# A change to a kernel

A Trainium2 kernel in Tile. Each change is traced through the code before it is run; then its result is given, and at the end why.

## The inputs

From the reference program:

~~~python
D_MODEL = 1024
BATCH = 1
SEQ = 256
DEPTH = 2
PL_DIM = 256
EPS = 1e-6
A_WIDTH = 512
A_GROUPS = 8
CONV_W = 3
SB_HEADS = 8
SB_HEAD_DIM = 64
SB_WIDTH = SB_HEADS * SB_HEAD_DIM
Q_BLOCK = 128
IN_EVEN = 3 * A_WIDTH + 3 * SB_WIDTH
MIX_EVEN = A_WIDTH + SB_WIDTH
C_WIDTH = 2048
C_GROUPS = 8
C_GROUP_DIM = C_WIDTH // C_GROUPS
CHUNK = 128
N_GROUPS = 4
EXP_PER_GROUP = 8
N_EXPERTS = N_GROUPS * EXP_PER_GROUP
TOP_K = 2
D_EXPERT = 256
N_EVEN = (DEPTH + 1) // 2
N_ODD = DEPTH // 2
kernel_name = "hybrid_conv_stickbreak_gmlp_hmoe"
_drawn_inputs = setup_inputs
def setup_inputs(seed: int = 0) -> dict:
    key = jax.random.key(seed)
    ks = jax.random.split(key, 24)
    D = D_MODEL
    return {
        "x": _nrm(ks[0], (BATCH, SEQ, D), 1.0),
        "p": _nrm(ks[1], (DEPTH, BATCH, SEQ, PL_DIM), 1.0),
        "norm_mix": _gain(ks[2], (DEPTH, D)),
        "norm_ffn": _gain(ks[3], (DEPTH, D)),
        "norm_pl": _gain(ks[4], (DEPTH, D)),
        "final_norm": _gain(ks[5], (D,)),
        "w_in_even": _nrm(ks[6], (N_EVEN, D, IN_EVEN), D ** -0.5),
        "conv_w_even": _nrm(ks[7], (N_EVEN, CONV_W, A_WIDTH), CONV_W ** -0.5),
        "w_out_even": _nrm(ks[8], (N_EVEN, MIX_EVEN, D), MIX_EVEN ** -0.5),
        "w_in_odd": _nrm(ks[9], (N_ODD, D, 2 * C_WIDTH), D ** -0.5),
        "g_v_odd": _gain(ks[10], (N_ODD, C_WIDTH)),
        "w_s_odd": _nrm(ks[11], (N_ODD, C_GROUPS, CHUNK, CHUNK), CHUNK ** -0.5),
        "b_s_odd": 1.0 + _nrm(ks[12], (N_ODD, C_GROUPS, CHUNK), 0.02),
        "w_out_odd": _nrm(ks[13], (N_ODD, C_WIDTH, D), C_WIDTH ** -0.5),
        "router_c": _nrm(ks[14], (DEPTH, D, N_GROUPS), D ** -0.5),
        "router_c_b": _nrm(ks[15], (DEPTH, N_GROUPS), 0.01),
        "router_f": _nrm(ks[16], (DEPTH, D, N_EXPERTS), D ** -0.5),
        "router_f_b": _nrm(ks[17], (DEPTH, N_EXPERTS), 0.01),
        "moe_w1": _nrm(ks[18], (DEPTH, N_EXPERTS, D, D_EXPERT), D ** -0.5),
        "moe_w3": _nrm(ks[19], (DEPTH, N_EXPERTS, D, D_EXPERT), D ** -0.5),
        "moe_w2": _nrm(ks[20], (DEPTH, N_EXPERTS, D_EXPERT, D), D_EXPERT ** -0.5),
        "w_pe": _nrm(ks[21], (DEPTH, PL_DIM, D), PL_DIM ** -0.5),
        "w_pg": _nrm(ks[22], (DEPTH, D, D), D ** -0.5),
    }
def setup_inputs(seed=0):
    import zlib
    import numpy as np
    out = dict(_drawn_inputs(seed))
    spreads = {}
    factors = {'norm_pl': 34.405,
     'final_norm': 7.271,
     'g_v_odd': 25.588,
     'b_s_odd': 17.959,
     'router_c_b': 24.66,
     'router_f_b': 3.669}
    for name, (base, spread) in spreads.items():
        noise = np.random.default_rng([zlib.crc32(name.encode()), seed]).standard_normal(out[name].shape)
        drawn = base * np.exp(spread * noise) if base else spread * noise
        out[name] = __import__('jax').numpy.asarray(drawn.astype(out[name].dtype))
    for name, factor in factors.items():
        out[name] = (out[name] * factor).astype(out[name].dtype)
    return out
~~~

## The kernel

This version passes the check below. Parts that the changes do not touch are left out, as marked.

~~~python
from contextlib import ExitStack
import concourse.bass as bass
import concourse.tile as tile
from concourse import mybir
from concourse.bass import ds
F32 = mybir.dt.float32
F32R = mybir.dt.float32r
BF16 = mybir.dt.bfloat16
I32 = mybir.dt.int32
AF = mybir.ActivationFunctionType
ALU = mybir.AluOpType
AX = mybir.AxisListType
P = 128
T = 256
D = 1024
KD = 8
EPS = 1e-6
NG = 4
EPG = 8
NE = 32
DE = 256
# ... lines 22 to 33 stand in the diff
         router_c, router_c_b, router_f, router_f_b,
# ... lines 35 to 40 stand in the diff
    bigp = ctx.enter_context(tc.tile_pool(name="bigp", bufs=BIG_BUFS))
    ap_ = ctx.enter_context(tc.tile_pool(name="actp", bufs=2))
    sp_ = ctx.enter_context(tc.tile_pool(name="smallp", bufs=2))
    pp = ctx.enter_context(tc.tile_pool(name="pp", bufs=2, space=bass.MemoryType.PSUM))
    def f(a):
        return a.bitcast(F32)
    def psum(name, tag="mm", dt=F32):
        n = 1024 if tag == "y" else 512
        return pp.tile([P, n], dt, name=name, tag=tag)
    def big(name, shape, dt=F32):
        return bigp.tile(shape, dt, name=name, tag="big")
# ... lines 52 to 55 left out
    def act(name, shape, dt=F32):
        return ap_.tile(shape, dt, name=name, tag=act_tag.get(name, name))
    def small(name, shape, dt=F32):
        return sp_.tile(shape, dt, name=name, tag=name)
    loads, units = [], []
    pos = {"load": 0, "split": 0, "take": 0}
    raws = {}
    def add_load(srcs, b):
        loads.append((srcs, b))
        return len(loads) - 1
    def add_chunk(src, b, eng="a", parts=1):
# ... lines 67 to 75 left out
    def emit_loads(upto):
        while pos["load"] < min(upto, len(loads)):
            i = pos["load"]
            srcs, b = loads[i]
            raw = rawp.tile([P, 2048], F32, name="raw", tag="raw")
            rv = raw.rearrange("p (a b) -> p a b", b=b)
            for src, o in srcs:
                nc.sync.dma_start(rv[:, o:o + src.shape[1], :], src)
            raws[i] = rv
            pos["load"] += 1
    done = {}
    def emit_split(i):
        b, pieces, eng = units[i]
        emit_loads(max(pc[0] for pc in pieces) + 1)
        wh = whp.tile([P, 2048], F32R, name="wh", tag="wh", bufs=WH_BUFS)
        wl = whp.tile([P, 2048], F32R, name="wl", tag="wl", bufs=WL_BUFS)
        wh = wh.rearrange("p (a b) -> p a b", b=b)
        wl = wl.rearrange("p (a b) -> p a b", b=b)
        for li, rs, ds_, cs in pieces:
            src = raws[li][:, rs, :]
# ... lines 96 to 100 left out
        done[i] = (wh, wl)
    def take():
        i = pos["take"]
        pos["take"] += 1
# ... lines 105 to 112 stand in the diff
    def row_chunks(w, c0, **kw):
        v = w[:, c0:c0 + 512].rearrange("(k p) n -> p k n", p=P)
        for k0 in (0, 4):
            add_chunk(v[:, k0:k0 + 4, :], 512, **kw)
    def out_chunk(w, kt, **kw):
        add_chunk(w.rearrange("(k p) n -> p k n", p=P)[:, kt:kt + 2, :], D, **kw)
    def moe_units(li):
        def w13(w, e):
            return add_load([(w[li, e].rearrange("(p k) n -> p k n", k=KD), 0)], DE)
        def half(l1, l3, k0):
            s = slice(k0, k0 + 4)
# ... lines 124 to 129 stand in the diff
                half(l1, l3, 0)
# ... lines 131 to 155 stand in the diff
    for b in range(4):
        row_chunks(w_in_odd[0], 2048 + 512 * b)
# ... lines 158 to 165 stand in the diff
        nc.tensor.matmul(ps, xl, wh, start=False, stop=False)
        nc.tensor.matmul(ps, xh, wl, start=False, stop=stop)
    h = cp.tile([P, 2, D], F32, name="h")
    def gain(row, eng=None):
        g = cp.tile([P, D], F32, name="grow", tag="grow", bufs=GROW_BUFS)
        (eng or nc.gpsimd).dma_start(g, row.to_broadcast([P, D]))
        return g
    nc.sync.dma_start(h[:, 0], x[0, 0:P, :])
    g_mix0 = gain(norm_mix[0:1, :], nc.sync)
# ... lines 175 to 182 left out
    ident = cp.tile([P, P], F32, name="ident")
    nc.vector.tensor_scalar(ident, jp, 0.0, None, op0=ALU.is_equal)
# ... lines 185 to 202 left out
    slots = cp.tile([P, NG, P], F32, name="slots")
    nc.gpsimd.iota(slots, pattern=[[256, NG], [1, P]], base=0, channel_multiplier=0,
                   allow_small_or_imprecise_dtypes=True)
# ... lines 206 to 214 left out
    gv_c = 12
    def make_cols():
        tpc = psum("tpc", "tp")
        nc.tensor.transpose(tpc[:, 0:28], rows, ident[0:28, 0:28])
# ... lines 219 to 226 stand in the diff
        return wr, br
    class Norm:
        def __init__(self, g):
            self.ss = small("ss", [P, 2, 2])
# ... lines 231 to 252 stand in the diff
            rb = act("rbc", [P, T])
            nc.vector.tensor_copy(rb, ps[:, 0:T])
            return rb
    def rstd_of(a, b):
# ... lines 257 to 261 left out
    def turn(norm, tt, n, hi, lo):
        tp = psum("tp", "tp")
        for j in range(4):
            k = 4 * n + j
            nc.tensor.transpose(tp[:, j * P:(j + 1) * P], norm.hg[:, tt, k * P:(k + 1) * P], ident)
        tv = tp.rearrange("p (k t) -> p k t", t=P)
        dh = hi[:, 4 * n:4 * n + 4, tt * P:(tt + 1) * P]
        nc.scalar.copy(dh, tv)
        nc.vector.tensor_tensor(lo[:, 4 * n:4 * n + 4, tt * P:(tt + 1) * P], tv, f(dh),
                                op=ALU.subtract)
    def proj_cols(xH, xL):
        wh, wl = take()
        ps = psum("pc")
        for c in range(2):
            o = ps[:, c * T:(c + 1) * T]
            s = slice(c * P, (c + 1) * P)
            for k in range(KD):
                nc.tensor.matmul(o, wh[:, k, s], xH[:, k, :], start=(k == 0), stop=False)
                nc.tensor.matmul(o, wh[:, k, s], xL[:, k, :], start=False, stop=False)
                nc.tensor.matmul(o, wl[:, k, s], xH[:, k, :], start=False, stop=(k == KD - 1))
        return ps.rearrange("p (c t) -> p c t", t=T)
    def proj_rows(xH, xL, tag="mm"):
        pss = [psum("pr", tag) for _ in range(2)]
        for i in range(2):
            wh, wl = take()
            for tt in range(2):
                s = slice(tt * P, (tt + 1) * P)
                for k in range(4):
                    kk = 4 * i + k
# ... lines 291 to 297 stand in the diff
            for n in range(2):
                c = slice(n * 512, (n + 1) * 512)
# ... lines 300 to 313 stand in the diff
        xH = big("xTH", [P, KD, T], F32R)
# ... lines 315 to 322 stand in the diff
        ps = proj_cols(xH, xL)
        rb = norm.rows()
        nc.vector.scalar_tensor_tensor(qk[:, 0, 0:2, :], ps, 0.125, bt(rb), op0=ALU.mult,
                                       op1=ALU.mult)
        ps = proj_cols(xH, xL)
        nc.vector.scalar_tensor_tensor(qk[:, 0, 2:4, :], ps, 0.125, bt(rb), op0=ALU.mult,
                                       op1=ALU.mult)
        rb2 = act("rbc", [P, T])
        nc.vector.tensor_tensor(rb2, rb, rb, op=ALU.mult)
        for i in range(2):
# ... lines 333 to 338 stand in the diff
        yH = big("yH", [P, 8, T], F32R)
        yL = big("yL", [P, 8, T], F32R)
        zs, sps, aTs = {}, {}, {}
        def att_z(hp):
# ... lines 343 to 362 left out
        def att_sum(hp):
            z, sp = zs[hp], sps[hp]
            for i in range(2):
                nc.tensor.matmul(z[:, i, 0:256], negtri, sp[:, i, 0:256], start=False, stop=True,
                                 skip_group_check=True)
                nc.tensor.matmul(z[:, i, 128:256], negones, sp[:, i, 256:384], start=False,
                                 stop=True, skip_group_check=True)
                nc.tensor.matmul(z[:, i, 256:384], negtri, sp[:, i, 256:384], start=False,
                                 stop=True, skip_group_check=True)
            nc.scalar.activation(sp, z[:, :, 0:384], AF.Exp)
            aTs[hp] = sp
        def att_av(hp):
# ... lines 375 to 379 left out
                nc.tensor.matmul(yb[:, i, 128:256], v[:, 1, vs], aT[:, i, 256:384], start=False,
                                 stop=True, skip_group_check=True)
            for i in range(2):
                rr = slice(i * 64, (i + 1) * 64)
# ... lines 384 to 402 stand in the diff
            acc = act("hs", [P, 2, T])
            for c in range(2):
                j = 2 * i + c
                nc.vector.tensor_scalar(acc[:, c], zc[:, c, 0:T], cols[:, j:j + 1], None,
                                        op0=ALU.mult)
                for w in (1, 2):
                    nc.vector.scalar_tensor_tensor(acc[:, c], zc[:, c, w:T + w],
# ... lines 410 to 428 stand in the diff
        v = [big("v0", [P, 4, 512]), big("v1", [P, 4, 512])]
        ssp = small("ssp", [P, 2, 4])
        for b in range(4):
            pss = proj_rows(xH, xL)
            if b == 0:
# ... lines 434 to 439 stand in the diff
                sq = act("junk", [P, 512], BF16)
                nc.vector.scalar_tensor_tensor(sq, v[tt][:, b, :], 1.0 / 2048, v[tt][:, b, :],
                                               op0=ALU.mult, op1=ALU.mult,
                                               accum_out=ssp[:, tt, b:b + 1])
# ... lines 444 to 449 left out
        ss = small("ssv", [P, 2, 2])
        nc.vector.tensor_tensor(ss, ssp[:, :, 0:2], ssp[:, :, 2:4], op=ALU.add)
        rv = rstd_of(ss[:, :, 0], ss[:, :, 1])
        wms = big("wms", [P, 2, 8, P])
        for c in range(2):
# ... lines 455 to 460 stand in the diff
            for j in range(2):
                dt = 2 * i + j
                for c in range(2):
                    vs = slice((dt % 4) * P, (dt % 4) * P + P)
# ... lines 465 to 467 left out
            for j in range(2):
                dt = 2 * i + j
                bb = b_bc[:, i, :].unsqueeze(1).to_broadcast([P, 2, P])
                nc.vector.scalar_tensor_tensor(
                    gt[:, j, :].rearrange("p (c t) -> p c t", t=P),
                    gps[:, j, :].rearrange("p (c t) -> p c t", t=P),
                    cols[:, gv_c + dt:gv_c + 1 + dt], bb, op0=ALU.mult, op1=ALU.add)
            nc.vector.tensor_tensor(gt, gt, u, op=ALU.mult)
            yH = act("yH", [P, 2, T], F32R)
# ... lines 477 to 490 stand in the diff
        for tt in range(2):
            tp = psum("tp", "tp")
            for k in range(2):
                nc.tensor.transpose(tp[:, k * P:(k + 1) * P], ptok[:, tt, k::2], ident)
            tv = tp[:, 0:256].rearrange("p (k t) -> p k t", t=P)
            dh = pH[:, :, tt * P:(tt + 1) * P]
# ... lines 497 to 521 stand in the diff
        for tt in range(2):
            o = lps[:, tt * 64:tt * 64 + 36]
            for k in range(KD):
                nc.tensor.matmul(o, hT[:, k, tt * P:(tt + 1) * P], wr[:, k, :], start=(k == 0),
# ... lines 526 to 531 stand in the diff
            m = small(tagp + "m", [P, 2])
            nc.vector.tensor_reduce(m, vals, axis=AX.X, op=ALU.max)
            eq = small(tagp + "e", [P, 2, n])
            nc.vector.tensor_tensor(eq, vals, bc(m, n), op=ALU.is_equal)
# ... lines 536 to 546 left out
        rps = psum("rps", "mm")
# ... lines 548 to 553 left out
        nc.tensor.matmul(rps[:, 8:12], ones_b, Gb[:, 1, :], start=False, stop=True)
        rsel = small("rsel", [P, 2, NG])
        nc.vector.tensor_tensor(rsel, rps[:, 0:8].rearrange("p (a b) -> p a b", b=NG), G,
                                op=ALU.mult)
# ... lines 558 to 577 stand in the diff
            else:
                nc.scalar.copy(dh[:, k0:k0 + 4, :], pv)
# ... lines 580 to 591 stand in the diff
        zc = small("zcs", [P, 2])
        nc.vector.tensor_reduce(zc, ec, axis=AX.X, op=ALU.add)
        pr = small("pr", [P, 2, NG, EPG])
# ... lines 595 to 598 left out
        m1, E1 = first_max(lsel, EPG, "f1")
# ... lines 600 to 603 left out
        nc.vector.tensor_tensor(lsel, lsel, bc(m1, EPG), op=ALU.subtract)
# ... lines 605 to 612 left out
        nc.vector.tensor_tensor(lsel, lsel, bc(rz, EPG), op=ALU.mult)
        comb = cp.tile([P, 2, NG * EPG + 1], F32, name="comb", tag="comb")
        nc.vector.tensor_tensor(comb[:, :, 0:NE].rearrange("p a (g e) -> p a g e", e=EPG),
# ... lines 616 to 623 stand in the diff
        nc.vector.tensor_copy(cmi, cmax)
        nc.vector.tensor_tensor(rsel, gbase, G, op=ALU.mult)
        kov = small("kov", [P, 2])
        nc.vector.tensor_reduce(kov, rsel, axis=AX.X, op=ALU.add)
        nc.vector.scalar_tensor_tensor(kov, key, -128.0, kov, op0=ALU.add, op1=ALU.subtract)
        def slot_rows(S, gi, name):
            n = EPG if gi is not None else NE
            c0 = EPG * gi if gi is not None else 0
# ... lines 632 to 641 stand in the diff
            nc.scalar.copy(st, ps[:, 128:128 + T])
            return gt, st
        def scatter(st, oH, oL, tt, n):
            s = slice(tt * P, (tt + 1) * P)
            c = slice(n * 512, (n + 1) * 512)
            ps = psum("sc", "tp")
# ... lines 648 to 664 stand in the diff
            nc.scalar.activation(sl, hps[e][:, 0:DE], AF.Silu, scale=gts[:, EPG:EPG + 1])
            he = act("he", [P, DE])
            nc.vector.scalar_tensor_tensor(he, sl, gts[:, e % EPG:e % EPG + 1],
                                           hps[e][:, DE:2 * DE], op0=ALU.mult, op1=ALU.mult)
            return he
        def turn_hidden(he):
            tp = psum("htp", "tp")
            for j in range(2):
                nc.tensor.transpose(tp[:, j * P:(j + 1) * P], he[:, j::2], ident)
            gH = act("gH", [P, 2, P], F32R)
            gL = act("gL", [P, 2, P], F32R)
            tv = tp[:, 0:256].rearrange("p (j t) -> p j t", t=P)
# ... lines 677 to 683 stand in the diff
            wh, wl = take()
            for n in range(2):
                c = slice(n * 512, (n + 1) * 512)
# ... lines 687 to 710 stand in the diff
                for tt in range(2):
                    extra.append(lambda tt=tt, n=n: scatter(st, o[:, 0], o[:, 1], tt, n))
# ... lines 713 to 723 stand in the diff
                with tc.For_i(0, NE, 1) as ei:
                    wt = {}
                    for nm, w, k in (("w1", moe_w1, KD), ("w3", moe_w3, KD), ("w2", moe_w2, 2)):
                        t = rawp.tile([P, 2048], F32, name=nm + "o", tag="raw")
                        wt[nm] = t.rearrange("p (a b) -> p a b", a=k)
                        nc.sync.dma_start(wt[nm], w[li, ds(ei, 1)].rearrange(
                            "o (p k) n -> p (o k) n", k=k))
                    hp = psum("hps", "mm")
                    for i, nm in enumerate(("w1", "w3")):
                        for k in range(KD):
                            nc.tensor.matmul(hp[:, i * DE:(i + 1) * DE], xg[:, k, :],
                                             wt[nm][:, k, :], start=(k == 0), stop=(k == KD - 1))
                    sl = act("sl", [P, DE])
                    nc.scalar.activation(sl, hp[:, 0:DE], AF.Silu, scale=gts[:, NE:NE + 1])
                    he = act("he", [P, DE])
                    nc.vector.scalar_tensor_tensor(he, sl, gts[:, ds(ei, 1)], hp[:, DE:2 * DE],
                                                   op0=ALU.mult, op1=ALU.mult)
                    tp = psum("htp", "tp")
                    for j in range(2):
# ... lines 743 to 797 stand in the diff
            for tt in range(2):
                gt = act("gt", [P, 512])
                nc.scalar.activation(gt, pss[tt], AF.Sigmoid, scale=r[:, tt:tt + 1])
# ... lines 801 to 807 stand in the diff
        t = act("ptok", [P, 2, 256])
        nc.gpsimd.dma_start(t, p[li, 0].rearrange("(a t) d -> t a d", t=P))
        return t
    def dump():
        for tt in range(2):
            nc.scalar.dma_start(out[0, tt * P:(tt + 1) * P, :], h[:, tt])
        ctx.close()
# ... lines 815 to 833 stand in the diff
    w_sT, b_bc = wsb[:, 0], wsb[:, 1]
    w_raw = big("w_raw", [P, 8, P])
    nc.gpsimd.dma_start(w_raw, w_s_odd[0].rearrange("g t s -> t g s"))
    nc.gpsimd.dma_start(b_bc.rearrange("p g t -> p (g t)"),
                        b_s_odd.rearrange("o g t -> o (g t)").to_broadcast([P, 1024]))
    r1 = router_operands(1)
    p1 = load_p(1)
    def make_w_sT():
        for g0 in (0, 4):
            tp = psum("wtp", "tp")
            for k in range(4):
# ... lines 845 to 858 stand in the diff
                                op0=ALU.mult)
        nc.sync.dma_start(out[0, tt * P:(tt + 1) * P, :], norm.hg[:, tt])
    ctx.close()
# ... lines 862 to 864 left out
def kernel(**inputs):
# ... lines 866 to 870 left out
    for name in _INS:
        a = np.ascontiguousarray(inputs[name])
        arrays[f"in_{name}_dram"] = a
        args.append(nc.dram_tensor(f"in_{name}_dram", a.shape, mybir.dt.from_np(a.dtype),
                                   kind="ExternalInput").ap())
    args.append(nc.dram_tensor("out_0_dram", (1, T, D), F32, kind="ExternalOutput").ap())
# ... lines 877 to 880 left out
~~~

## The check

Each version is built for the chip and then run in the instruction-level simulator with its race detector on. The run must end, and the outputs must be finite and agree with the reference within bounds. A version can fail by a data race, a semaphore race, a deadlock, NaN or inf, wrong values, a read of memory that it has not written, or a refusal by the build. The simulator fills memory that was never written with NaN and refuses most reads of bytes that still belong to an earlier tile. Tile gives a tile its slot at its first write; tiles of one tag take their slots in the order in which the code first writes them, while other ready work may be reordered; a deadlock over slots is found when the kernel is built.

## Change 1, to the kernel above

~~~diff
--- before.py
+++ after.py
@@ -22,12 +22,13 @@
 HEADS = 8
 NEG = -1.0e30
 RAW_BUFS = 6
-GROW_BUFS = 1
-WH_BUFS = 4
+WH_BUFS = 3
 WL_BUFS = 3
 AHEAD = 2
 BIG_BUFS = 6
+GROW_BUFS = 1
 OVER_AT = 20
+EVEN_ENG = "aadada"
 def body(tc, x, p, norm_mix, norm_ffn, norm_pl, final_norm,
          w_in_even, conv_w_even, w_out_even,
          w_in_odd, g_v_odd, w_s_odd, b_s_odd, w_out_odd,
@@ -35,6 +36,7 @@
          moe_w1, moe_w3, moe_w2, w_pe, w_pg, out, stop=None):
     nc = tc.nc
     ctx = ExitStack()
+    ctx.enter_context(tc.manual_schedule())
     cp = ctx.enter_context(tc.tile_pool(name="cp", bufs=1))
     rawp = ctx.enter_context(tc.tile_pool(name="rawp", bufs=RAW_BUFS))
     whp = ctx.enter_context(tc.tile_pool(name="whp", bufs=2))
@@ -105,8 +107,7 @@
         while pos["split"] < min(i + 1 + AHEAD, len(units)):
             emit_split(pos["split"])
             pos["split"] += 1
-        last = max(pc[0] for pc in units[i][1])
-        emit_loads(last + RAW_BUFS)
+        emit_loads(max(pc[0] for pc in units[pos["split"] - 1][1]) + 1 + RAW_BUFS - 2)
         return done.pop(i)
     def col_chunk(w, c0, **kw):
         add_chunk(w[:, c0:c0 + 256].rearrange("(k p) n -> p k n", p=P), 256, **kw)
@@ -124,6 +125,8 @@
             units.append((512, [(l1, s, slice(0, 4), slice(0, DE)),
                                 (l3, s, slice(0, 4), slice(DE, 2 * DE))], "a"))
         for e in range(NE + 1):
+            if e == NE - 1:
+                pe_chunk(li, 1)
             if e < NE:
                 l1 = w13(moe_w1, e)
                 l3 = w13(moe_w3, e)
@@ -131,25 +134,34 @@
                 half(l1, l3, 4)
             if e > 0:
                 add_chunk(moe_w2[li, e - 1].rearrange("(p j) n -> p j n", j=2), D)
+    pe_load = {}
+    def pe_chunk(li, n):
+        src = w_pe[li].rearrange("(p j) n -> p j n", j=2)[:, :, n * 512:(n + 1) * 512]
+        pe_load[li, n] = add_load([(src, 0)], 512)
+    def pe_split(li, n):
+        li_ = pe_load[li, n]
+        emit_loads(li_ + 1)
+        src = raws.pop(li_)[:, 0:2, :]
+        wh = cp.tile([P, 2, 512], F32R, name="wpeH", tag="wpeH")
+        wl = cp.tile([P, 2, 512], F32R, name="wpeL", tag="wpeL")
+        nc.scalar.copy(wh, src)
+        nc.vector.tensor_tensor(wl, src, f(wh), op=ALU.subtract)
+        return wh, wl
     wi, wo = w_in_even[0], w_out_even[0]
     col_chunk(wi, 1536, parts=2, eng="d")
     for c0 in (1792, 2048, 2304):
         col_chunk(wi, c0)
     row_chunks(wi, 2560)
     for i in range(2):
-        for c0 in (0, 1024, 512):
-            col_chunk(wi, c0 + 256 * i, eng="d")
+        for j, c0 in enumerate((0, 1024, 512)):
+            col_chunk(wi, c0 + 256 * i, eng=EVEN_ENG[3 * i + j])
     EVEN_ORDER = [4, 6, 0, 2]
-    for kt in EVEN_ORDER:
-        out_chunk(wo, kt, eng="d")
-    def pe_unit(li, n):
-        src = w_pe[li].rearrange("(p j) n -> p j n", j=2)[:, :, n * 512:(n + 1) * 512]
-        l = add_load([(src, 0)], 512)
-        units.append((512, [(l, slice(0, 2), slice(0, 2), slice(0, 512))], "a"))
+    for i, kt in enumerate(EVEN_ORDER):
+        if i == 3:
+            pe_chunk(0, 0)
+        out_chunk(wo, kt)
     def layer_units(li):
-        pe_unit(li, 0)
         moe_units(li)
-        pe_unit(li, 1)
         for c0 in (0, 512):
             row_chunks(w_pg[li], c0)
     layer_units(0)
@@ -158,8 +170,10 @@
     col_chunk(w_in_odd[0], 0)
     for i in range(8):
         if i < 7:
-            col_chunk(w_in_odd[0], 256 * (i + 1), eng="d")
-        out_chunk(w_out_odd[0], 2 * i, eng="d")
+            col_chunk(w_in_odd[0], 256 * (i + 1))
+        else:
+            pe_chunk(1, 0)
+        out_chunk(w_out_odd[0], 2 * i)
     layer_units(1)
     def mm3(ps, xh, xl, wh, wl, start, stop):
         nc.tensor.matmul(ps, xh, wh, start=start, stop=False)
@@ -219,8 +233,8 @@
         nc.vector.tensor_copy(cols, tpc[:, 0:28])
     def router_operands(li):
         wr = cp.tile([P, KD, 36], F32, name=f"wr{li}", tag="wr", bufs=2)
-        nc.gpsimd.dma_start(wr[:, :, 0:NG], router_c[li].rearrange("(p k) n -> p k n", k=KD))
-        nc.gpsimd.dma_start(wr[:, :, NG:36], router_f[li].rearrange("(p k) n -> p k n", k=KD))
+        nc.gpsimd.dma_start(wr[:, :, 0:NG], router_c[li].rearrange("(k p) n -> p k n", p=P))
+        nc.gpsimd.dma_start(wr[:, :, NG:36], router_f[li].rearrange("(k p) n -> p k n", p=P))
         br = cp.tile([P, 36], F32, name=f"br{li}", tag="br", bufs=2)
         nc.gpsimd.dma_start(br[:, 0:NG], router_c_b[li:li + 1, :].to_broadcast([P, NG]))
         nc.gpsimd.dma_start(br[:, NG:36], router_f_b[li:li + 1, :].to_broadcast([P, NE]))
@@ -231,22 +245,22 @@
             self.g = g
             self.hg = big("hg", [P, 2, D])
             self.r = None
-        def quarter(self, tt, n, eng="a"):
+        def gained(self, tt, n):
             c = slice(n * 512, (n + 1) * 512)
             nc.vector.tensor_tensor(self.hg[:, tt, c], h[:, tt, c], self.g[:, c], op=ALU.mult)
+        def square(self, tt, n):
+            c = slice(n * 512, (n + 1) * 512)
             junk = act("junk", [P, 512], BF16)
-            if eng == "a":
-                nc.scalar.activation(junk, h[:, tt, c], AF.Square, scale=1.0 / 32.0,
-                                     accum_out=self.ss[:, tt, n:n + 1])
-            else:
-                nc.vector.scalar_tensor_tensor(junk, h[:, tt, c], 1.0 / D, h[:, tt, c],
-                                               op0=ALU.mult, op1=ALU.mult,
-                                               accum_out=self.ss[:, tt, n:n + 1])
+            nc.scalar.activation(junk, h[:, tt, c], AF.Square, scale=1.0 / 32.0,
+                                 accum_out=self.ss[:, tt, n:n + 1])
+        def quarter(self, tt, n):
+            self.gained(tt, n)
+            self.square(tt, n)
         def rstd(self):
             self.r = rstd_of(self.ss[:, :, 0], self.ss[:, :, 1])
             return self.r
         def rows(self):
-            ps = psum("rb", "mm")
+            ps = psum("rb", "tp")
             for tt in range(2):
                 nc.tensor.transpose(ps[:, tt * P:(tt + 1) * P],
                                     self.r[:, tt:tt + 1].to_broadcast([P, P]), ident)
@@ -291,7 +305,7 @@
                     mm3(pss[tt], xH[:, kk, s], xL[:, kk, s], wh[:, k, :], wl[:, k, :],
                         kk == 0, kk == KD - 1)
         return pss
-    def out_acc(ps, ys, first, last):
+    def out_acc(ps, ys, first, last, after=None):
         wh, wl = take()
         for tt in range(2):
             s = slice(tt * P, (tt + 1) * P)
@@ -300,14 +314,28 @@
                 for j, (yH, yL) in enumerate(ys):
                     mm3(ps[tt][:, c], yH[:, s], yL[:, s], wh[:, j, c], wl[:, j, c],
                         first and j == 0, last and j == 1)
+                if after is not None:
+                    after(tt, n)
     def add_h(ps, tt, n):
         c = slice(n * 512, (n + 1) * 512)
         nc.vector.tensor_tensor(h[:, tt, c], h[:, tt, c], ps, op=ALU.add)
-    def finish_mixer(ops, norm):
-        for tt in range(2):
-            for n in range(2):
-                add_h(ops[tt][:, n * 512:(n + 1) * 512], tt, n)
-                norm.quarter(tt, n)
+    def turn_plain(norm, tt, n, hT):
+        tp = psum("tp", "tp")
+        for j in range(4):
+            k = 4 * n + j
+            nc.tensor.transpose(tp[:, j * P:(j + 1) * P], norm.hg[:, tt, k * P:(k + 1) * P], ident)
+        nc.scalar.copy(hT[:, 4 * n:4 * n + 4, tt * P:(tt + 1) * P],
+                       tp.rearrange("p (k t) -> p k t", t=P))
+    def finish_mixer(ops, ys, nxt):
+        hT = big("hT", [P, KD, T])
+        def after(tt, n):
+            add_h(ops[tt][:, n * 512:(n + 1) * 512], tt, n)
+            nxt.quarter(tt, n)
+            if tt == 1:
+                turn_plain(nxt, 0, n, hT)
+        out_acc(ops, ys, False, True, after)
+        turn_plain(nxt, 1, 0, hT)
+        return hT
     def bt(a):
         return a.unsqueeze(1).to_broadcast([P, 2, T])
     def even_mixer(norm, g_next, ptok):
@@ -315,8 +343,12 @@
         xL = big("xTL", [P, KD, T], F32R)
         for tt in range(2):
             for n in range(2):
-                norm.quarter(tt, n)
+                norm.gained(tt, n)
+            for n in range(2):
                 turn(norm, tt, n, xH, xL)
+        for tt in range(2):
+            for n in range(2):
+                norm.square(tt, n)
         r = norm.rstd()
         make_cols()
         qk = big("qk", [P, 2, 4, T])
@@ -333,6 +365,7 @@
             ps = proj_cols(xH, xL)
             nc.vector.tensor_tensor(qk[:, 1, 2 * i:2 * i + 2, :], ps, bt(rb), op=ALU.mult)
         vps = proj_rows(xH, xL)
+        pT = turn_p(ptok)
         v = big("v", [P, 2, 512])
         for tt in range(2):
             nc.scalar.activation(v[:, tt], vps[tt], AF.Copy, scale=r[:, tt:tt + 1])
@@ -384,19 +417,7 @@
                 nc.scalar.copy(yH[rr, 4 + hp, :], yb[rr, i, :])
                 nc.vector.tensor_tensor(yL[rr, 4 + hp, :], yb[rr, i, :], f(yH[rr, 4 + hp, :]),
                                         op=ALU.subtract)
-        steps = {0: [(att_z, 0), (att_z, 1)], 1: [(att_sum, 0), (att_sum, 1)],
-                 2: [(att_av, 0), (att_av, 1), (att_z, 2), (att_z, 3)],
-                 3: [(att_sum, 2), (att_sum, 3)], 4: [(att_av, 2), (att_av, 3)]}
-        for i in range(2):
-            def go(s):
-                for fn, hp in steps.get(3 * i + s, []):
-                    fn(hp)
-            go(0)
-            hps = proj_cols(xH, xL)
-            hs = act("hs", [P, 2, T])
-            nc.vector.tensor_tensor(hs, hps, bt(rb2), op=ALU.mult)
-            go(1)
-            gps = proj_cols(xH, xL)
+        def conv(gps, hs, i):
             zc = act("zc", [P, 2, T + 2])
             nc.vector.memset(zc[:, :, 0:2], 0.0)
             nc.vector.tensor_tensor(zc[:, :, 2:T + 2], gps, hs, op=ALU.mult)
@@ -410,19 +431,43 @@
                                                    cols[:, 4 * w + j:4 * w + j + 1], acc[:, c],
                                                    op0=ALU.mult, op1=ALU.add)
             nc.vector.tensor_tensor(acc, acc, bt(rb), op=ALU.mult)
-            go(2)
-            bps = proj_cols(xH, xL)
+            return acc
+        def conv_out(bps, acc, i):
             nc.vector.tensor_tensor(acc, bps, acc, op=ALU.mult)
             nc.scalar.copy(yH[:, 2 * i:2 * i + 2, :], acc)
             nc.vector.tensor_tensor(yL[:, 2 * i:2 * i + 2, :], acc, f(yH[:, 2 * i:2 * i + 2, :]),
                                     op=ALU.subtract)
-        pT = turn_p(ptok)
+        att_z(0)
+        att_z(1)
+        for i in range(2):
+            hps = proj_cols(xH, xL)
+            hs = act("hs", [P, 2, T])
+            nc.vector.tensor_tensor(hs, hps, bt(rb2), op=ALU.mult)
+            att_sum(2 * i) if i == 0 else att_av(2)
+            att_sum(1) if i == 0 else att_av(3)
+            gps = proj_cols(xH, xL)
+            acc = conv(gps, hs, i)
+            if i == 0:
+                att_av(0)
+                att_av(1)
+                att_z(2)
+                att_z(3)
+            bps = proj_cols(xH, xL)
+            conv_out(bps, acc, i)
+            if i == 0:
+                att_sum(2)
+                att_sum(3)
         ops = [psum("ops", "y") for _ in range(2)]
+        nxt = Norm(g_next)
         for i, kt in enumerate(EVEN_ORDER):
-            out_acc(ops, [(yH[:, kt + j, :], yL[:, kt + j, :]) for j in range(2)], i == 0, i == 3)
-        nxt = Norm(g_next)
-        finish_mixer(ops, nxt)
-        return nxt, pT
+            ys = [(yH[:, kt + j, :], yL[:, kt + j, :]) for j in range(2)]
+            if i < 3:
+                out_acc(ops, ys, i == 0, False)
+            if i == 2:
+                pT = pT + pe_split(0, 0)
+            if i == 3:
+                hT = finish_mixer(ops, ys, nxt)
+        return nxt, hT, pT
     def odd_mixer(norm, xH, xL, w_sT, b_bc, make_w_sT, g_next, ptok):
         r = norm.rstd()
         rb = None
@@ -434,6 +479,7 @@
                 rb = norm.rows()
             if b == 2:
                 make_w_sT()
+                pT = turn_p(ptok)
             for tt in range(2):
                 nc.scalar.activation(v[tt][:, b, :], pss[tt], AF.Gelu_apprx_tanh,
                                      scale=r[:, tt:tt + 1])
@@ -455,6 +501,7 @@
             nc.vector.tensor_scalar(wms[:, c], w_sT, rv[:, c:c + 1], None, op0=ALU.mult)
         u_next = proj_u()
         ops = [psum("ops", "y") for _ in range(2)]
+        nxt = Norm(g_next)
         for i in range(8):
             u = u_next
             gps = psum("gps", "tp").rearrange("p (j t) -> p j t", t=T)
@@ -477,14 +524,15 @@
             yL = act("yL", [P, 2, T], F32R)
             nc.scalar.copy(yH, gt)
             nc.vector.tensor_tensor(yL, gt, f(yH), op=ALU.subtract)
+            ys = [(yH[:, j, :], yL[:, j, :]) for j in range(2)]
             if i < 7:
                 u_next = proj_u()
+                out_acc(ops, ys, i == 0, False)
+                if i == 6:
+                    pT = pT + pe_split(1, 0)
             else:
-                pT = turn_p(ptok)
-            out_acc(ops, [(yH[:, j, :], yL[:, j, :]) for j in range(2)], i == 0, i == 7)
-        nxt = Norm(g_next)
-        finish_mixer(ops, nxt)
-        return nxt, pT
+                hT = finish_mixer(ops, ys, nxt)
+        return nxt, hT, pT
     def turn_p(ptok):
         pH = cp.tile([P, 2, T], F32R, name="pH", tag="pH")
         pL = cp.tile([P, 2, T], F32R, name="pL", tag="pL")
@@ -497,25 +545,19 @@
             nc.scalar.copy(dh, tv)
             nc.vector.tensor_tensor(pL[:, :, tt * P:(tt + 1) * P], tv, f(dh), op=ALU.subtract)
         return pH, pL
-    def embed(pT, pe, n):
-        pH, pL = pT
-        wh, wl = take()
-        for tt in range(2):
+    def embed(pT, pe, n, tts=(0, 1)):
+        pH, pL, wh, wl = pT
+        for tt in tts:
             s = slice(tt * P, (tt + 1) * P)
-            ps = psum("peps", "mm")
+            ps = psum("peps", "y")[:, 0:512]
             for j in range(2):
                 mm3(ps, pH[:, j, s], pL[:, j, s], wh[:, j, :], wl[:, j, :], j == 0, j == 1)
             nc.scalar.copy(pe[:, tt, n * 512:(n + 1) * 512], ps)
-    def moe(li, norm, wr, br, pT, g_next):
+    def moe(li, norm, hT, wr, br, pT, g_next):
         hg = norm.hg
-        hT = big("hT", [P, KD, T])
-        for tt in range(2):
-            for k0 in (0, 4):
-                tp = psum("tp", "tp")
-                for k in range(4):
-                    nc.tensor.transpose(tp[:, k * P:(k + 1) * P], hg[:, tt, k0 + k::KD], ident)
-                nc.scalar.copy(hT[:, k0:k0 + 4, tt * P:(tt + 1) * P],
-                               tp.rearrange("p (k t) -> p k t", t=P))
+        pe = big("pe", [P, 2, D])
+        embed(pT, pe, 0, (0,))
+        turn_plain(norm, 1, 1, hT)
         r = norm.rstd()
         lps = psum("lps", "mm")
         lg = small("lg", [P, 2, 36])
@@ -526,6 +568,7 @@
                                  stop=(k == KD - 1))
             nc.vector.scalar_tensor_tensor(lg[:, tt], o, r[:, tt:tt + 1], br, op0=ALU.mult,
                                            op1=ALU.add)
+        embed(pT, pe, 0, (1,))
         def bc(a, n):
             return a.unsqueeze(2).to_broadcast([P, 2, n])
         def first_max(vals, n, tagp, extra=None):
@@ -558,20 +601,34 @@
         key = small("key", [P, 2])
         nc.vector.tensor_reduce(key, rsel, axis=AX.X, op=ALU.add)
         Ss, state = {}, {}
+        hps, ys = {}, {}
+        def up(e, half):
+            gi = e // EPG
+            if half == 0:
+                hps[e] = psum("hps", "mm")
+            wh, wl = take()
+            for k in range(4):
+                kk = 4 * half + k
+                mm3(hps[e], xgH[:, gi % 2, kk, :], xgL[:, gi % 2, kk, :], wh[:, k, :], wl[:, k, :],
+                    kk == 0, kk == KD - 1)
         xgH = big("xgH", [P, 2, KD, P], F32R)
         xgL = big("xgL", [P, 2, KD, P], F32R)
         def select(gi):
-            S = act("S", [P, 2, P])
+            S = act("S", [P, 2, P], F32R)
             for tt in range(2):
                 nc.vector.tensor_scalar(S[:, tt], slots[:, gi, :], key[:, tt:tt + 1], None,
                                         op0=ALU.is_equal)
             Ss[gi] = S
-        def gather(S, k0, dh, dl, dfull=None):
+        def gather(S, k0, dh, dl, dfull=None, exact=None):
             ps = psum("gat", "tp")
+            srcs = [(hgH, S), (hgL, S)] if exact is None else [(hg, f(S))]
             for k in range(4):
+                i = 0
                 for tt in range(2):
-                    nc.tensor.matmul(ps[:, k * P:(k + 1) * P], hg[:, tt, k0 + k::KD], S[:, tt],
-                                     start=(tt == 0), stop=(tt == 1))
+                    for src, sel in srcs:
+                        nc.tensor.matmul(ps[:, k * P:(k + 1) * P], src[:, tt, k0 + k::KD],
+                                         sel[:, tt], start=(i == 0), stop=(i == 2 * len(srcs) - 1))
+                        i += 1
             pv = ps.rearrange("p (k t) -> p k t", t=P)
             if dfull is not None:
                 nc.scalar.copy(dfull[:, k0:k0 + 4, :], pv)
@@ -580,12 +637,18 @@
                 nc.vector.tensor_tensor(dl[:, k0:k0 + 4, :], pv, f(dh[:, k0:k0 + 4, :]),
                                         op=ALU.subtract)
         def gather_group(gi, k0):
-            gather(Ss[gi], k0, xgH[:, gi % 2], xgL[:, gi % 2])
+            gather(Ss[gi], k0, xgH[:, gi % 2], xgL[:, gi % 2], exact=True if gi == 0 else None)
         select(0)
         gather_group(0, 0)
         gather_group(0, 4)
-        pe = big("pe", [P, 2, D])
-        embed(pT, pe, 0)
+        hgH = big("hgH", [P, 2, D], F32R)
+        hgL = big("hgL", [P, 2, D], F32R)
+        def split_h(tt):
+            nc.scalar.copy(hgH[:, tt], hg[:, tt])
+            nc.vector.tensor_tensor(hgL[:, tt], hg[:, tt], f(hgH[:, tt]), op=ALU.subtract)
+        rk = small("rk", [P, NG])
+        nc.vector.tensor_copy(rk, rps[:, 8:12])
+        up(0, 0)
         ec = small("ec", [P, 2, NG])
         nc.vector.tensor_tensor(ec, lc, bc(mc, NG), op=ALU.subtract)
         nc.scalar.activation(ec, ec, AF.Exp)
@@ -616,8 +679,6 @@
                                 lsel.unsqueeze(2).to_broadcast([P, 2, NG, EPG]),
                                 G.unsqueeze(3).to_broadcast([P, 2, NG, EPG]), op=ALU.mult)
         nc.vector.tensor_copy(comb[:, :, NE:NE + 1], r.unsqueeze(2))
-        rk = small("rk", [P, NG])
-        nc.vector.tensor_copy(rk, rps[:, 8:12])
         cmax = small("cmax", [P, 1])
         nc.vector.tensor_reduce(cmax, rk, axis=AX.X, op=ALU.max)
         cmi = small("cmi", [P, 1], I32)
@@ -632,10 +693,10 @@
             ps = psum("sl", "tp")
             for o, c, m in ((0, c0, n), (n, NE, 1)):
                 for tt in range(2):
-                    nc.tensor.matmul(ps[:, o:o + m], S[:, tt], comb[:, tt, c:c + m],
+                    nc.tensor.matmul(ps[:, o:o + m], f(S)[:, tt], comb[:, tt, c:c + m],
                                      start=(tt == 0), stop=(tt == 1))
             for tt in range(2):
-                nc.tensor.transpose(ps[:, 128 + tt * P:128 + (tt + 1) * P], S[:, tt], ident)
+                nc.tensor.transpose(ps[:, 128 + tt * P:128 + (tt + 1) * P], f(S)[:, tt], ident)
             gt = small(name, [P, n + 1])
             nc.vector.tensor_copy(gt, ps[:, 0:n + 1])
             st = act("ST", [P, T], F32R)
@@ -648,17 +709,6 @@
             nc.tensor.matmul(ps, st[:, s], oH[:, c], start=True, stop=False)
             nc.tensor.matmul(ps, st[:, s], oL[:, c], start=False, stop=True)
             add_h(ps, tt, n)
-        state[0] = slot_rows(Ss[0], 0, "gts")
-        hps, ys = {}, {}
-        def up(e, half):
-            gi = e // EPG
-            if half == 0:
-                hps[e] = psum("hps", "mm")
-            wh, wl = take()
-            for k in range(4):
-                kk = 4 * half + k
-                mm3(hps[e], xgH[:, gi % 2, kk, :], xgL[:, gi % 2, kk, :], wh[:, k, :], wl[:, k, :],
-                    kk == 0, kk == KD - 1)
         def hidden(e):
             gts = state[e // EPG][0]
             sl = act("sl", [P, DE])
@@ -677,7 +727,7 @@
             nc.scalar.copy(gH, tv)
             nc.vector.tensor_tensor(gL, tv, f(gH), op=ALU.subtract)
             return gH, gL
-        def down(e, gH, gL):
+        def down(e, gH, gL, after=None):
             gi = e // EPG
             if e % EPG == 0:
                 ys[gi] = psum("yps", "y")
@@ -687,24 +737,21 @@
                 for j in range(2):
                     mm3(ys[gi][:, c], gH[:, j, :], gL[:, j, :], wh[:, j, c], wl[:, j, c],
                         e % EPG == 0 and j == 0, e % EPG == EPG - 1 and j == 1)
-        def group_out(gi):
-            o = big("o", [P, 2, D], F32R)
-            for n in range(2):
-                c = slice(n * 512, (n + 1) * 512)
-                nc.scalar.copy(o[:, 0, c], ys[gi][:, c])
-                nc.vector.tensor_tensor(o[:, 1, c], ys[gi][:, c], f(o[:, 0, c]), op=ALU.subtract)
-            return o
+                if after is not None:
+                    after(n)
+        def group_out(gi, n, o):
+            c = slice(n * 512, (n + 1) * 512)
+            nc.scalar.copy(o[:, 0, c], ys[gi][:, c])
+            nc.vector.tensor_tensor(o[:, 1, c], ys[gi][:, c], f(o[:, 0, c]), op=ALU.subtract)
         extra = []
         def pop():
             if extra:
                 extra.pop(0)()
         def queue_in(gi):
-            def a():
-                select(gi)
-                gather_group(gi, 0)
             def c():
                 state[gi] = slot_rows(Ss[gi], gi, "gts")
-            extra.extend([a, lambda: gather_group(gi, 4), c])
+            extra.extend([lambda: select(gi), lambda: gather_group(gi, 0),
+                          lambda: gather_group(gi, 4), c])
         def queue_out(gi, o):
             st = state[gi][1]
             for n in range(2):
@@ -713,11 +760,12 @@
         def overflow():
             cnt = nc.values_load(cmi[0:1, 0:1], min_val=0, max_val=T)
             with tc.If(cnt > P):
-                S = act("Sov", [P, 2, P])
+                S = act("Sov", [P, 2, P], F32R)
                 for tt in range(2):
                     nc.vector.tensor_scalar(S[:, tt], slots[:, 0, :], kov[:, tt:tt + 1], None,
                                             op0=ALU.is_equal)
-                xg = big("xgo", [P, KD, P])
+                ovf = big("ovf", [P, 2, D])
+                xg = ovf[:, 0].rearrange("p (k t) -> p k t", t=P)
                 gather(S, 0, None, None, xg)
                 gather(S, 4, None, None, xg)
                 gts, st = slot_rows(S, None, "gtso")
@@ -743,55 +791,69 @@
                         nc.tensor.transpose(tp[:, j * P:(j + 1) * P], he[:, j::2], ident)
                     gT = act("gTo", [P, 2, P])
                     nc.vector.tensor_copy(gT, tp[:, 0:256].rearrange("p (j t) -> p j t", t=P))
-                    o = big("oo", [P, 2, D], F32R)
                     for n in range(2):
                         c = slice(n * 512, (n + 1) * 512)
                         yp = psum("yop", "tp")
                         for j in range(2):
                             nc.tensor.matmul(yp, gT[:, j, :], wt["w2"][:, j, c], start=(j == 0),
                                              stop=(j == 1))
-                        nc.scalar.copy(o[:, 0, c], yp)
-                        nc.vector.tensor_tensor(o[:, 1, c], yp, f(o[:, 0, c]), op=ALU.subtract)
+                        nc.scalar.copy(ovf[:, 1, c], yp)
                     for tt in range(2):
                         for n in range(2):
-                            scatter(st, o[:, 0], o[:, 1], tt, n)
-        prev = None
-        for e in range(NE + 1):
+                            c = slice(n * 512, (n + 1) * 512)
+                            ps = psum("sc", "tp")
+                            nc.tensor.matmul(ps, f(st)[:, tt * P:(tt + 1) * P], ovf[:, 1, c],
+                                             start=True, stop=True)
+                            add_h(ps, tt, n)
+        up(0, 1)
+        state[0] = slot_rows(Ss[0], 0, "gts")
+        he = {0: hidden(0)}
+        extra.extend([lambda: split_h(0), lambda: split_h(1)])
+        for e in range(1, NE + 1):
             if e < NE:
-                if e % EPG == EPG - 3 and e // EPG < NG - 1:
+                if e % EPG == EPG - 4 and e // EPG < NG - 1:
                     queue_in(e // EPG + 1)
                 if e == OVER_AT:
                     overflow()
                 up(e, 0)
-                if prev is not None:
-                    gHL = turn_hidden(prev[1])
+                gHL = turn_hidden(he.pop(e - 1))
                 pop()
                 up(e, 1)
-                he = hidden(e)
+                if e == NE - 1:
+                    wpe1 = pe_split(li, 1)
+                he[e] = hidden(e)
                 pop()
             else:
-                gHL = turn_hidden(prev[1])
-            if prev is not None:
-                down(prev[0], *gHL)
-                if prev[0] % EPG == EPG - 1:
-                    queue_out(prev[0] // EPG, group_out(prev[0] // EPG))
-            pop()
-            prev = (e, he) if e < NE else None
+                gHL = turn_hidden(he.pop(e - 1))
+            if e == NE:
+                break
+            down(e - 1, *gHL)
+            if e % EPG == 0:
+                o = big("o", [P, 2, D], F32R)
+                for n in range(2):
+                    group_out(e // EPG - 1, n, o)
+                queue_out(e // EPG - 1, o)
+            else:
+                pop()
+        assert not extra
+        o = big("o", [P, 2, D], F32R)
+        down(NE - 1, *gHL, after=lambda n: group_out(NG - 1, n, o))
         nxt = Norm(g_next())
-        for n in range(2):
-            for tt in range(2):
-                pop()
-                nxt.quarter(tt, n)
-        return pe, nxt
-    def per_layer(norm, pT, pe, g_next, after=None):
+        queue_out(NG - 1, o)
+        return pe, nxt, pT[0:2] + wpe1, [lambda: pop() for _ in range(4)]
+    def per_layer(norm, pT, pe, arrive, g_next, after=None):
         xH = big("xTH", [P, KD, T], F32R)
         xL = big("xTL", [P, KD, T], F32R)
-        for n in range(2):
-            for tt in range(2):
-                turn(norm, tt, n, xH, xL)
+        quarters = [(0, 0), (1, 0), (0, 1), (1, 1)]
+        for i, (tt, n) in enumerate(quarters):
+            arrive[i]()
+            norm.quarter(tt, n)
+            if i == 1:
+                embed(pT, pe, 1, (0,))
+            turn(norm, tt, n, xH, xL)
+        embed(pT, pe, 1, (1,))
         r = norm.rstd()
-        embed(pT, pe, 1)
-        nxt = Norm(g_next)
+        nxt = Norm(g_next())
         for n in range(2):
             c = slice(n * 512, (n + 1) * 512)
             pss = proj_rows(xH, xL)
@@ -801,7 +863,8 @@
                 nc.vector.tensor_tensor(gt, gt, pe[:, tt, c], op=ALU.mult)
                 nc.vector.tensor_tensor(h[:, tt, c], h[:, tt, c], gt, op=ALU.add)
                 nxt.quarter(tt, n)
-                if after is not None:
+            if after is not None:
+                for tt in range(2):
                     after(nxt, tt, n)
         return nxt
     def load_p(li):
@@ -815,19 +878,15 @@
     r0 = router_operands(0)
     p0 = load_p(0)
     g_ffn0 = gain(norm_ffn[0:1, :])
-    norm, pT = even_mixer(Norm(g_mix0), g_ffn0, p0)
-    if stop == "m0":
-        return dump()
-    pe, norm = moe(0, norm, *r0, pT, lambda: gain(norm_pl[0:1, :]))
-    if stop == "moe0":
-        return dump()
+    norm, hT, pT = even_mixer(Norm(g_mix0), g_ffn0, p0)
+    pe, norm, pT, arrive = moe(0, norm, hT, *r0, pT, lambda: gain(norm_pl[0:1, :]))
     xT = {}
     def turn_next(nxt, tt, n):
         if not xT:
             xT["h"] = big("xTH1", [P, KD, T], F32R)
             xT["l"] = big("xTL1", [P, KD, T], F32R)
         turn(nxt, tt, n, xT["h"], xT["l"])
-    norm = per_layer(norm, pT, pe, gain(norm_mix[1:2, :]), turn_next)
+    norm = per_layer(norm, pT, pe, arrive, lambda: gain(norm_mix[1:2, :]), turn_next)
     if stop == "pl0":
         return dump()
     wsb = big("wsb", [P, 2, 8, P])
@@ -845,14 +904,10 @@
                 nc.tensor.transpose(tp[:, k * P:(k + 1) * P], w_raw[:, g0 + k, :], ident)
             nc.vector.tensor_tensor(w_sT[:, g0:g0 + 4, :], tp.rearrange("p (k t) -> p k t", t=P),
                                     causal.unsqueeze(1).to_broadcast([P, 4, P]), op=ALU.mult)
-    norm, pT = odd_mixer(norm, xT["h"], xT["l"], w_sT, b_bc, make_w_sT,
-                         gain(norm_ffn[1:2, :]), p1)
-    if stop == "m1":
-        return dump()
-    pe, norm = moe(1, norm, *r1, pT, lambda: gain(norm_pl[1:2, :]))
-    if stop == "moe1":
-        return dump()
-    norm = per_layer(norm, pT, pe, gain(final_norm.unsqueeze(0)))
+    norm, hT, pT = odd_mixer(norm, xT["h"], xT["l"], w_sT, b_bc, make_w_sT,
+                             gain(norm_ffn[1:2, :]), p1)
+    pe, norm, pT, arrive = moe(1, norm, hT, *r1, pT, lambda: gain(norm_pl[1:2, :]))
+    norm = per_layer(norm, pT, pe, arrive, lambda: gain(final_norm.unsqueeze(0)))
     r = norm.rstd()
     for tt in range(2):
         nc.vector.tensor_scalar(norm.hg[:, tt], norm.hg[:, tt], r[:, tt:tt + 1], None,
~~~

### Trace

1. Inventory, in diff order.
- Constants: `WH_BUFS` 4 to 3, `EVEN_ENG` added, `GROW_BUFS` still 1.
- `body`: `tc.manual_schedule()` entered.
- `take`: prefetch bound now follows the last split unit, plus `RAW_BUFS - 2`.
- `pe_unit` becomes `pe_chunk` and `pe_split` (tags raw, wpeH, wpeL).
- Router weights re-laid as `(k p)`.
- `Norm` split into `gained` and `square`; `rows` uses tag tp.
- `out_acc` gets `after`; `turn_plain` and `finish_mixer` write hT (big).
- Even mixer: attention steps written out, `turn_p` earlier. Odd mixer likewise.
- `embed` uses PSUM tag y.
- moe: S in F32R, hgH and hgL (big), `gather` with `exact`, `up` earlier, queue order, overflow on one ovf tile, scatters handed to `per_layer` through `arrive`.
- `per_layer`: quarters and turns interleaved, gain made lazily.

2. Units against takes. Per expert the units are half, half, w2(e-1). The takes are `up(0,0)`, `up(0,1)`, then `up(1,0)`, `up(1,1)`, `down(0)`, up to e=31 with `down(30)`, then `down(31)`. These match, and the pe loads are no longer units. The odd mixer takes col(i+1), out(i) for i=0..6, then out(7), as listed.

3. wh with three slots: `take()` of unit i splits up to i+2. Unit i-1's matmuls are written before that call, so units i, i+1, i+2 fill exactly three. Unit i+2's split waits only on matmuls already queued.

4. Raw slots near the even pe load. Call it q: the last out chunk is q+1, l1(0) q+2, l3(0) q+3. Third `out_acc`: splits reach half0(0), M=q+3, loads go through q+7. Unreleased are q, q+2, q+3 (half1 pending) and q+4..q+7, seven tiles for six slots. Does q+7 wait for ever? It sits on the sync queue. Its release is either `pe_split(0, 0)` or half1's split, on ScalarE and VectorE, and both read loads issued before it. With queues kept per engine no cycle closes. Only one global in-order slot assignment would stop here.

5. The same question for `g_ffn0 = gain(...)`: one grow slot, and g_mix0's readers (`gained`) come later in the code. The DMA is on the gpsimd queue; the readers are VectorE and need h and g_mix0, both loaded by sync. Again no engine cycle. What `manual_schedule` does beyond keeping written order is not printed.

6. Overflow's raw tiles at e=20. The last take is w2(18)=m; splits reach half1(20), M=m+2, loads through m+6. Four are pending (m+3..m+6), two slots free, three tiles w1o, w3o, w2o. w2o's DMA waits for w1o's matmuls, which need only w1o, inside the same body. It closes per engine.

7. Big slots (6).
- Start of moe: hg, hT, pe. hT ends with `lps`.
- At e=1: hg, pe, xgH, xgL, hgH, hgL make six. `split_h` ends hg, since the overflow gather reads hgH and hgL.
- At e=8, o is sixth. Its four scatters pop three at e=9 and one at e=10, so ovf at e=20 finds a slot (group 1's o, made at e=16, ends by e=18).
- `per_layer`, n=0 with `turn_next`: pe, xTH, xTL, the new hg, xTH1, xTL1 make six.
- Odd: xTH1, xTL1, wsb, w_raw, v0, v1 make six, then wms after w_raw ends in `make_w_sT`.

8. Queue of extras. Two `split_h` pops happen at e=1, before `select(1)` at e=4. `queue_in(1)` at e=4: select, gather 0, gather 4 at e=4, rows at e=5; used at e=8. At e=12 group 2 writes xgH slot 0, whose last reader was `up(7,1)`. At e=24 the four scatters are gone by e=26, so `assert not extra` holds. ST: group 0 ends at e=10, group 2 starts at e=13; overflow's ST takes group 1's, ended at e=18.

9. Layout. `turn_plain` puts column k*128+p in hT[p,k], and the router weights now use `(k p)`. Gather keeps `k0 + k::KD`, matching `(p k)` of w13. hT quarters: (0,0) and (0,1) inside `after` for tt=1, (1,0) after the loop, (1,1) in moe. All eight k blocks are written before `lps`.

10. Gather arithmetic: the exact form has i=0..1, stop at 1; the split form i=0..3, stop at 3. Each k group closes before the next start in the same bank. The Trainium skill's PSUM page says a first matmul clears bits, not data, so finished columns survive. S is 0 or 1, exact in F32R, and hgH plus hgL keeps the residual. Both operands are F32R in the split form and both F32 in the exact one.

11. PSUM slots: mm, tp two banks each, y four: eight. `rows` uses tp while b==0 holds both mm tiles. The `rk` copy, written before `up(0, 0)`, ends `rps`. `embed` on y follows the mixer's `ops` reads; in `per_layer` it follows `group_out`.

12. Is wpeH overwritten early? `pe_split(li, 1)` at e=31 follows both n=0 embeds; `pe_split(1, 0)` follows layer 0's n=1 embeds. pH for layer 1 is written at b==2, also after those. wpeH and wpeL add 8 KiB, and the dropped wh slot gives 8 KiB back.

13. `arrive` order is (tt,n) = (0,0),(1,0),(0,1),(1,1), equal to `quarters` and to `queue_out`, so each `norm.quarter` reads h after its scatter. Lazy gain in `per_layer` comes after all four quarters.

14. The attention calls keep their former order. Hidden lines hold the z and yb tags; the printed order asks nothing new of them.

15. Forecast: dataflow closes everywhere. The riskiest places are the slots of steps 4 to 6, where a tile is requested before its slot's last reader is written. They close because readers and waiting DMA are on different queues; a stricter `manual_schedule` would make them a build-time deadlock. A pass is expected, with that as the main reserve.

Verdict before the run: it passes the check (chance of passing: 69 in 100).

### Result

The version deadlocked.

~~~text
DeadlockException: Deadlock detected!
Tile w1o_2932 (needed by I-2868, BassTileConditionalBlock from kernel.py::762) is waiting for a slot of tag 'raw' of pool 'rawp' (bufs=6); only 4 of that tag's slots are held (by raw_2748, raw_2789, raw_2816, raw_2818), but this control-flow block can't start until as many are free as its body uses.
If the tiles on a line above must be live at the same time, raise bufs= for their tag or give some of them another tag.
  line 932, in kernel: with tile.TileContext(nc) as tc:
~~~

## Trying a fix

The message says that the conditional block of `overflow()` needs tag raw for w1o, and that four of six slots are held while its body uses more than the two left: w1o, w3o and w2o. Let m be the load of w2(18), the last `take()` before e=20. Splits reach the second half of expert 20, whose last load is m+2. The new bound in `take` ends at m+2+1+4, so loads run through m+6 and m+3 to m+6 are held. Their splits stand behind the block. Step 6 counted this, but a block whose body uses no more than `bufs` tiles of a tag starts only with slots free for all of these that are not yet held. The old bound stopped at m+5, leaving three. A repair that keeps w1o, w3o and w2o on tag raw must leave three free at the block; one less load in the bound does so and also relieves the seven-for-six places, such as step 4's.

~~~diff
--- before.py
+++ after.py
@@ -108,5 +108,5 @@
             emit_split(pos["split"])
             pos["split"] += 1
-        emit_loads(max(pc[0] for pc in units[pos["split"] - 1][1]) + 1 + RAW_BUFS - 2)
+        emit_loads(max(pc[0] for pc in units[pos["split"] - 1][1]) + 1 + RAW_BUFS - 3)
         return done.pop(i)
     def col_chunk(w, c0, **kw):
~~~

At e=20 loads now run through m+5, so three raw tiles are held and three slots are free, exactly what w1o, w3o and w2o use in both layers. `emit_split` and `pe_split` still issue any load they need, so no read loses its load, and no space is added. The margin is zero. What remains is a fault behind the deadlock, in later slots, in the second layer or in the numbers; the recounted slots close, so a pass is likelier. Chance of passing: 82 in 100.

The patched version passed the check.

The run confirms that one load fewer in `take` cures the deadlock in both layers and leaves results within bounds; the patched version was not run on a chip. Three free slots for three tiles leave no margin. The patch gives up one load of prefetch at each `take`, while the rest of the change stays. That the seven-for-six places needed relief is not shown, since the message names only the block.

## Why change 1 failed

The message gives the deciding rule: the conditional block cannot start until as many slots of tag raw are free as its body uses. In this build no work written after the block freed the third slot first, so ordering stops. Before the change, `emit_loads(last + RAW_BUFS)` protected the same three-tile body. That version had no `manual_schedule()` either; how much that contributed was not run.

On a chip. The build stops while the instructions are being ordered, so no program exists and nothing reaches a chip.

The trace in hindsight. Step 6 went wrong. It counted correctly, "Four are pending (m+3..m+6), two slots free, three tiles", then closed with "w2o's DMA waits for w1o's matmuls ... It closes per engine". It assumed that slots inside the conditional body are handed out one at a time, as in straight-line code. A conditional block is scheduled as one discrete unit, so its whole slot need must be met at entry. Step 6 never compared the removed bound with the new one, though the diff showed both.

Step 15 repeated the per-engine argument and tied the deadlock risk to a stricter `manual_schedule`, missing the block-entry rule.

Step 4 found seven tiles for six slots at the third `out_acc`. The message does not name that place. The patched version loads only through q+6, six tiles, so it does not have that excess.

To carry over. When a change moves what is loaded or held ahead of a conditional block, such as a prefetch bound, take each tag of which the block uses no more than `bufs` tiles, add the tiles still held at the block's entry to the further ones that its body uses, and compare the sum with `bufs`. A release inside the body or written after it must not be counted on to let the block start.
